# A change to a kernel

A Trainium2 kernel in raw Bass. Each change is traced through the code before it is run; then its result is given, and at the end why.

## The inputs

From the reference program:

~~~python
D_MODEL = 1024
BATCH = 1
SEQ = 256
DEPTH = 2
N_HEADS = 16
HEAD_DIM = D_MODEL // N_HEADS
N_MIXERS = 2
DILATED_GROUPS = ((128, 1), (512, 4), (2048, 16))
N_DIL_GROUPS = len(DILATED_GROUPS)
N_KV_HEADS = 4
Q_PER_KV = N_HEADS // N_KV_HEADS
Q_BLOCK = 128
GRID_W = 64
ROPE_THETA = 10000.0
D_FF = (7 * D_MODEL) // 2
N_EXPERTS = 8
TOP_K = 2
N_MOD = 6
EPS = 1e-6
NEG_INF = -1e30
kernel_name = 'hybrid_dilated_axial_moe_encoder'
_drawn_inputs = setup_inputs
def setup_inputs(seed: int = 0) -> dict:
    key = jax.random.key(seed)
    ks = jax.random.split(key, 18)
    f32 = jnp.float32
    D = D_MODEL
    def nrm(k, shape, fan_in):
        return jax.random.normal(k, shape, f32) * (fan_in ** -0.5)
    return {
        'x': jax.random.normal(ks[0], (BATCH, SEQ, D), f32),
        'c': jax.random.normal(ks[1], (BATCH, D), f32),
        'mod_w': nrm(ks[2], (DEPTH, D, N_MOD * D), D),
        'mod_b': 0.02 * jax.random.normal(ks[3], (DEPTH, N_MOD * D), f32),
        'norm_g': 1.0 + 0.02 * jax.random.normal(ks[4], (DEPTH, 4, D), f32),
        'l0_w_in': nrm(ks[5], (D, N_DIL_GROUPS * 3 * D), D),
        'l0_w_out': nrm(ks[6], (D, D), D),
        'l0_ffn_w_gate': nrm(ks[7], (D, D_FF), D),
        'l0_ffn_w_up': nrm(ks[8], (D, D_FF), D),
        'l0_ffn_w_down': nrm(ks[9], (D_FF, D), D_FF),
        'l1_w_in': nrm(ks[10], (D, D + 2 * N_KV_HEADS * HEAD_DIM), D),
        'l1_q_norm_g': 1.0 + 0.02 * jax.random.normal(ks[11], (HEAD_DIM,), f32),
        'l1_k_norm_g': 1.0 + 0.02 * jax.random.normal(ks[12], (HEAD_DIM,), f32),
        'l1_w_out': nrm(ks[13], (D, D), D),
        'l1_router_w': nrm(ks[14], (D, N_EXPERTS), D),
        'l1_exp_w_gate': nrm(ks[15], (N_EXPERTS, D, D_FF), D),
        'l1_exp_w_up': nrm(ks[16], (N_EXPERTS, D, D_FF), D),
        'l1_exp_w_down': nrm(ks[17], (N_EXPERTS, D_FF, D), D_FF),
    }
def setup_inputs(seed=0):
    import zlib
    import numpy as np
    out = dict(_drawn_inputs(seed))
    spreads = {}
    factors = {'l1_q_norm_g': 3.654, 'l1_k_norm_g': 3.653}
    for name, (base, spread) in spreads.items():
        noise = np.random.default_rng([zlib.crc32(name.encode()), seed]).standard_normal(out[name].shape)
        drawn = base * np.exp(spread * noise) if base else spread * noise
        out[name] = __import__('jax').numpy.asarray(drawn.astype(out[name].dtype))
    for name, factor in factors.items():
        out[name] = (out[name] * factor).astype(out[name].dtype)
    return out
~~~

## The kernel

This version passes the check below. Parts that the changes do not touch are left out, as marked.

~~~python
from contextlib import ExitStack
import numpy as np
import concourse.bass as bass
from concourse import mybir
F32 = mybir.dt.float32
F32R = mybir.dt.float32r
BF16 = mybir.dt.bfloat16
I32 = mybir.dt.int32
ALU = mybir.AluOpType
ACT = mybir.ActivationFunctionType
AX = mybir.AxisListType.X
DGE_RING = 3072
# ... lines 13 to 18 left out
P = 128
D = 1024
T = 256
NT = T // P
KC = D // P
NH = 16
DH = D // NH
# ... lines 26 to 29 left out
FF = 3584
NE = 8
NEXTRA = 3
NPASS = NE + NEXTRA
# ... lines 34 to 36 left out
BANK = 512
RAW = 6
SPL = 3
# ... lines 40 to 42 left out
N_QKV_HALF = NG * 3 * 2
M_WO0 = M_QKV + 2 * N_QKV_HALF
M_FFN = M_WO0 + 4
NHALF = FF // 256
M_IN1 = M_FFN + 3 * NHALF
N_IN1 = 6
V_FFN = 8
M_WO1 = M_IN1 + N_IN1
# ... lines 51 to 57 stand in the diff
    c = np.zeros((P, NCONST), np.float32)
    c[:, C_ID:C_ID + P] = np.eye(P)
    c[:, C_ONE:C_ONE + P] = 1.0
    c[:, C_UP:C_UP + P] = np.triu(np.ones((P, P)), 1)
    c[:, C_IOTA:C_IOTA + P] = np.arange(P)
    c[:, C_DESC:C_DESC + NE] = NE - np.arange(NE)
    c[:, C_EI:C_EI + NE] = np.arange(NE)
    q = DH // 4
    freq = (np.float32(10000.0) ** (-np.arange(q, dtype=np.float32) / q)).astype(np.float32)
    for tt in range(NT):
        t = tt * P + np.arange(P)
        for n, pos in enumerate((t // GRID_W, t % GRID_W)):
# ... lines 70 to 76 left out
        for g, dil in enumerate(DILATIONS):
# ... lines 78 to 81 left out
def slope(h):
    return float(np.exp2(np.float32(-8.0 * (h + 1) / NH)))
def build(nc, dram, out):
    ctx = ExitStack()
    with ctx:
        def sb(name, shape, dt=F32):
            return ctx.enter_context(nc.sbuf_tensor(name, shape, dt))
        def sem(name):
            return ctx.enter_context(nc.semaphore(name))
# ... lines 91 to 93 left out
        mraw = [sb(f"mraw{i}", [P, D]) for i in range(MRAW)]
# ... lines 95 to 134 left out
        hhi = sb("hhi", [P, BANK], F32R)
        hlo = sb("hlo", [P, BANK], F32R)
        yacc = arena[:, 4096:6144].rearrange("p (t c) -> p t c", t=NT)
        ye = arena[:, 6144:7168]
        xg = arena[:, 7168:8192].rearrange("p (k t) -> p k t", k=KC)
        Sel = arena[:, 8192:8448].rearrange("p (t s) -> p t s", t=NT)
        Sg = arena[:, 8448:8704].rearrange("p (t s) -> p t s", t=NT)
        SgT = arena[:, 8704:8960]
# ... lines 143 to 145 left out
        cur = sb("cur", [P, 8])
        warm = sb("warm", [P, 1])
        idf = sb("idf", [P, 16])
        ids = sb("ids", [1, 16], I32)
# ... lines 150 to 158 left out
        ident = cst[:, C_ID:C_ID + P]
        ones = cst[:, C_ONE:C_ONE + P]
        upper = cst[:, C_UP:C_UP + P]
        iota = cst[:, C_IOTA:C_IOTA + P]
        ps = ctx.enter_context(nc.psum_tensor("ps", [P, 8 * BANK], F32))
        def bank(b, a=0, z=BANK):
            return ps[:, b * BANK + a:b * BANK + z]
# ... lines 166 to 172 left out
        w_used = sem("w_used")
# ... lines 174 to 191 left out
        alo_done = sem("alo_done")
# ... lines 193 to 195 left out
        gb_done = sem("gb_done")
# ... lines 197 to 211 left out
        silu_done = sem("silu_done")
        h_ready = sem("h_ready")
        t_done = sem("t_done")
        hhi_done = sem("hhi_done")
        hlo_done = sem("hlo_done")
# ... lines 217 to 221 left out
        e_gate = sem("e_gate")
        counted = sem("counted")
        routed = sem("routed")
# ... lines 225 to 228 left out
        selT_e = sem("selT_e")
        gath = sem("gath")
        xg_done = sem("xg_done")
        ye_done = sem("ye_done")
        scat = sem("scat")
        y_add = sem("y_add")
# ... lines 235 to 249 left out
        def _(sp):
            def fetch(s, rr, src, dims):
                waits(sp, lo_done, s - RAW + 1 + 6 * rr)
                k, n = dims
                sp.dma_start(raw[s % RAW][:, :].rearrange("p (k n) -> p k n", k=k), src).then_inc(landed[s % RAW], 16)
            def columns(w, c0, n=256):
                return w[:, bass.ds(c0, n)].rearrange("(k p) c -> p k c", p=P)
            def rows_of(w, r0, n=256):
                return w[bass.ds(r0, n), :].rearrange("(k p) c -> p k c", p=P)
            w_in = dram["l0_w_in"]
            def qkv_group(half, g, rr):
                for n in range(3):
                    for c in range(2):
                        fetch(M_QKV + n * 2 + c, rr, columns(w_in, half * 512 + g * 3 * D + n * D + c * 256),
                              (KC, 256))
            sp.wait_ge(mod_used, 13)
            qkv_group(0, 0, 0)
            sp.dma_start(cst[:, C_DIST:NCONST], dram["consts"][:, C_DIST:NCONST]).then_inc(dist_landed, 16)
            with sp.Fori(1, NG) as g:
                qkv_group(0, g, g)
            with sp.Fori(0, NG) as g:
                qkv_group(1, g, g + NG)
            for k in range(4):
                fetch(M_WO0 + k, 0, rows_of(dram["l0_w_out"], 256 * k), (2, D))
            def gate_up(h, s, rr):
                fetch(s, rr, columns(dram["l0_ffn_w_gate"], h * 256), (KC, 256))
                fetch(s + 1, rr, columns(dram["l0_ffn_w_up"], h * 256), (KC, 256))
            def down(h, s, rr):
                fetch(s, rr, rows_of(dram["l0_ffn_w_down"], h * 256), (2, D))
            gate_up(0, M_FFN, 0)
            with sp.Fori(0, (NHALF - 2) // 2) as i:
                for k in range(2):
                    gate_up(2 * i + k + 1, M_FFN + 2 + 3 * k, i)
                    down(2 * i + k, M_FFN + 4 + 3 * k, i)
            gate_up(NHALF - 1, M_FFN + 3 * NHALF - 4, 0)
            down(NHALF - 2, M_FFN + 3 * NHALF - 2, 0)
            down(NHALF - 1, M_FFN + 3 * NHALF - 1, 0)
            for k in range(N_IN1):
                fetch(M_IN1 + k, 0, columns(dram["l1_w_in"], 256 * k), (KC, 256))
            for k in range(4):
                fetch(M_WO1 + k, 0, rows_of(dram["l1_w_out"], 256 * k), (2, D))
# ... lines 291 to 318 stand in the diff
        @block.gpsimd
        def _(pool):
            def fetch_vector(layer, v):
                for kc in range(KC):
                    waits(pool, mod_used, 48 * layer + 8 * v + kc - MRAW + 1)
                    src = dram["mod_w"][layer, kc * P:(kc + 1) * P, bass.ds(v * D, D)]
                    pool.dma_start(mraw[kc % MRAW][:, :], src).then_inc(mod_landed[kc % MRAW], 16)
            fetch_vector(0, 0)
            with pool.Fori(1, 6) as v:
                fetch_vector(0, v)
            with pool.Fori(0, 6) as v:
                fetch_vector(1, v)
        @block.scalar
        def _(act):
            def high(s, rr=0):
                act.wait_ge(landed[s % RAW], 16 * (s // RAW + 1) + 16 * rr)
                waits(act, w_used, s - SPL + 1 + 6 * rr)
                act.activation(whi[s % SPL][:, :], raw[s % RAW][:, :], ACT.Copy).then_inc(hi_done, 1)
            def squares(c, srcs, wait_for=None):
                act.activation(warm[:, :], ones[:, 0:1], ACT.Sqrt)
# ... lines 339 to 345 left out
            def modulated(k, split=True):
# ... lines 347 to 354 left out
                if split:
                    for q in range(4):
# ... lines 357 to 360 left out
                        act.activation(ahi[:, 2 * q:2 * q + 2, :], ht[:, 2 * q:2 * q + 2, :],
                                       ACT.Copy).then_inc(ahi_done, 1)
            def gate_row(k):
                act.wait_ge(gbp_done, k + 1)
                act.activation(gb[:, :], ps[:, 4 * BANK:6 * BANK], ACT.Copy).then_inc(gb_done, 1)
# ... lines 366 to 375 left out
            act.activation(ccol[:, :], vcol[:, 64:72], ACT.Silu).then_inc(c_act, 1)
# ... lines 377 to 381 left out
            with act.Fori(0, 2) as half:
                for k in range(N_QKV_HALF):
                    g, n, c = k // 6, k // 2 % 3, k % 2
                    act.wait_ge(w_used, k + 1 + N_QKV_HALF * half)
# ... lines 386 to 395 left out
                for t in range(20):
# ... lines 397 to 400 left out
                    if 2 <= t <= 17:
                        u = t - 2
                        act.wait_ge(pt_done, 16 * half + u + 1)
                        act.activation(PT[:, u % 2, 0:BANK], bank(4), ACT.Copy).then_inc(pte_a, 1)
                    if t >= 7 and t % 4 == 3:
                        jp = t // 4 - 1
                        act.wait_ge(pv_done, 16 * half + 4 * jp + 4)
                        act.activation(oT[:, bass.ds(half * 4 + jp, 1), :].rearrange("p a t -> p (a t)"),
                                       bank(6 + jp % 2, 0, T), ACT.Copy).then_inc(o_done, 1)
            def mixer_out(at, m, sub, pairs):
                for q in range(4):
                    act.wait_ge(o_done, pairs - 6 + 2 * q)
                    act.activation(ahi[:, 2 * q:2 * q + 2, :], oT[:, 2 * q:2 * q + 2, :],
                                   ACT.Copy).then_inc(ahi_done, 1)
# ... lines 415 to 427 left out
            def silu(f, used):
                act.wait_ge(w_used, used)
                waits(act, h_ready, f)
                act.activation(sgl, bank(4), ACT.Silu).then_inc(silu_done, 1)
            def hidden_high(f):
                act.wait_ge(t_done, f + 1)
                act.activation(hhi[:, :], bank(6), ACT.Copy).then_inc(hhi_done, 1)
# ... lines 435 to 453 left out
            for k in range(N_IN1):
                act.wait_ge(w_used, M_IN1 + k + 1)
# ... lines 456 to 459 left out
                act.activation(qkv[:, :, k * 256:k * 256 + 256], bank(k % 2).rearrange("p (t c) -> p t c", t=NT),
                               ACT.Copy).then_inc(in1_evac, 1)
                high(M_IN1 + k + SPL)
# ... lines 463 to 465 left out
            for q in range(6):
                act.wait_ge(pt_done, 32 + q + 1)
                src = bank(4 + q % 2)
                if q < 4:
                    ins = act.activation(QT1[:, 2 * q:2 * q + 2, :], src, ACT.Copy, scale=float(DH) ** -0.5)
                else:
                    ins = act.activation(KT1[:, 2 * q - 8:2 * q - 6, :], src, ACT.Copy)
                ins.then_inc(q1_evac, 1)
            for t in range(20):
# ... lines 475 to 480 left out
                                             accum_out=den[:, 2 * u + r:2 * u + r + 1])
                    ins.then_inc(e_done, 1)
                if t >= 5 and t % 2:
                    i = (t - 5) // 2
                    act.wait_ge(pv_done, 32 + 2 * i + 2)
                    act.activation(oT[:, i, :], bank(6 + i % 2, 0, T), ACT.Copy).then_inc(o_done, 1)
            mixer_out(4, M_WO1, 2, 16)
            before_channel(2)
# ... lines 489 to 530 stand in the diff
            def ready(s, rr=0):
                pe.wait_ge(lo_done, s + 1 + 6 * rr)
            def products(dst, stat, mov, start, stop):
                pe.matmul(dst, stat[0], mov[0], start=start, stop=False, skip_group_check=True)
                pe.matmul(dst, stat[0], mov[1], start=False, stop=False, skip_group_check=True)
                return pe.matmul(dst, stat[1], mov[0], start=False, stop=stop, skip_group_check=True)
            def act_T(kc, a, z):
                return ahi[:, kc, a:z], alo[:, kc, a:z]
            def weights(s, a, z):
                return whi[s % SPL][:, a:z], wlo[s % SPL][:, a:z]
            def tokens_by_columns(b, s, rr=0, stage=None):
                ready(s, rr)
                for tt in range(NT):
                    for kc in range(KC):
                        if stage is not None and tt == 0 and kc % 2 == 0:
                            pe.wait_ge(alo_done, 4 * stage + kc // 2 + 1)
                        ins = products(bank(b, tt * 256, tt * 256 + 256), act_T(kc, tt * P, tt * P + P),
                                       weights(s, kc * 256, kc * 256 + 256), kc == 0, kc == KC - 1)
                ins.then_inc(w_used, 1)
            def columns_by_tokens(b, s, rr=0, stage=None):
                ready(s, rr)
                for c in range(2):
                    for kc in range(KC):
                        if stage is not None and c == 0 and kc % 2 == 0:
                            pe.wait_ge(alo_done, 4 * stage + kc // 2 + 1)
                        ins = products(bank(b, c * T, c * T + T), weights(s, kc * 256 + c * P, kc * 256 + c * P + P),
                                       act_T(kc, 0, T), kc == 0, kc == KC - 1)
                ins.then_inc(w_used, 1)
# ... lines 559 to 577 left out
            def spread_gate(sub):
                pe.wait_ge(dg_done, sub + 1)
                for kc in range(KC):
                    ins = pe.matmul(ps[:, 4 * BANK + kc * P:4 * BANK + (kc + 1) * P], ones, dg[:, kc * P:(kc + 1) * P],
                                    start=True, stop=True)
                ins.then_inc(gbp_done, 1)
            pe.wait_ge(vectors, VECTORS)
            pe.transpose(bank(4, 0, 72), rows[0:72, 0, :], ident[0:72, 0:72])
            pe.transpose(bank(4, 128, 224), rows[0:96, 1, :], ident[0:96, 0:96]).then_inc(turned, 1)
# ... lines 587 to 644 left out
            def mixer_out(k, m, sub):
                for j in range(4):
                    pe.wait_ge(alo_done, 4 * k + j + 1)
# ... lines 648 to 659 left out
                    ins.then_inc(w_used, 1)
            mixer_out(1, M_WO0, 0)
            transpose_stream(1, lambda: pe.wait_ge(xn_done, 4))
            def open_banks(n):
                for b in range(n):
                    pe.matmul(bank(b), zb[:, 0:P], zb[:, :], start=True, stop=False, skip_group_check=True)
            def hidden_T(f, dense):
                pe.wait_ge(h_ready, f + 1)
                for fc in range(4):
                    at = (fc % 2 * 256 + fc // 2 * P) if dense else fc * P
                    ins = pe.transpose(bank(6, fc * P, fc * P + P), hsb[:, at:at + P], ident)
                ins.then_inc(t_done, 1)
            def down_tile(f, s, rr, fc0, dense, last=False):
                if fc0 == 0:
                    pe.wait_ge(hlo_done, f + 1)
                ready(s, rr)
                for tt in range(NT if dense else 1):
                    for n in range(2):
                        for k in range(2):
                            fc = (2 * k + tt) if dense else fc0 + k
                            ins = products(bank(2 * tt + n), (hhi[:, fc * P:fc * P + P], hlo[:, fc * P:fc * P + P]),
                                           weights(s, k * D + n * BANK, k * D + n * BANK + BANK), False, last and k == 1)
                    if dense and last and tt == 0:
                        ins.then_inc(first_out, 1)
                ins.then_inc(w_used, 1)
            def dense_step(f, s, rr, V=None):
                pe.wait_ge(silu_done, f)
# ... lines 687 to 731 left out
            for t in range(19):
# ... lines 733 to 745 left out
                if t >= 3:
# ... lines 747 to 750 left out
                    for r in range(2):
                        for tk in range(NT):
                            at = D + NKV * DH + i // 2 * DH
                            ins = pe.matmul(ps[64 * r:64 * r + DH, (6 + i % 2) * BANK + tt * P:
                                               (6 + i % 2) * BANK + tt * P + P],
# ... lines 756 to 759 left out
            def logits_part(q):
                for kc in (2 * q, 2 * q + 1):
                    for tt in range(NT):
                        ins = pe.matmul(bank(6 + tt, 0, NE), ht[:, kc, tt * P:tt * P + P], rw[:, kc, :],
                                        start=(kc == 0), stop=(kc == KC - 1))
# ... lines 765 to 771 left out
            mask = [rt[:, R["mask"] + tt * NE:R["mask"] + tt * NE + NE] for tt in range(NT)]
            for at, first, second in ((0, ones, ones), (NE, upper, None), (2 * NE, ones, upper)):
                pe.matmul(bank(5, at, at + NE), first, mask[0], start=True, stop=second is None)
                if second is not None:
                    ins = pe.matmul(bank(5, at, at + NE), second, mask[1], start=False, stop=True)
            ins.then_inc(counted, 1)
            def gather(p):
                pe.wait_ge(sel_done, p + 1)
                for kc in range(KC):
                    for tt in range(NT):
                        ins = pe.matmul(ps[:, 2 * BANK + kc * P:2 * BANK + (kc + 1) * P], xo[:, tt, kc * P:(kc + 1) * P],
                                        Sel[:, tt, :], start=(tt == 0), stop=(tt == 1))
                    if kc % 4 == 3:
                        ins.then_inc(gath, 1)
            def expert_tiles(b, s, rr):
                for k in range(2):
                    ready(s + k, rr)
                    for kk in range(4):
                        kc = 4 * k + kk
# ... lines 791 to 838 stand in the diff
                dve.wait_ge(hi_done, s + 1 + 6 * rr)
                waits(dve, w_used, s - SPL + 1 + 6 * rr)
                dve.tensor_tensor(wlo[s % SPL][:, :], raw[s % RAW][:, :], whi[s % SPL][:, :].bitcast(F32),
                                  ALU.subtract).then_inc(lo_done, 1)
            def mod_tile(V, kc):
                dve.wait_ge(mod_landed[kc % MRAW], 16 * (2 * V + kc // MRAW + 1))
                src, c = mraw[kc % MRAW][:, :], ccol[:, kc:kc + 1]
                if kc == 0:
                    waits(dve, colsum, V)
                    dve.tensor_scalar(acc[:, :], src, c, None, ALU.mult).then_inc(mod_used, 1)
                else:
                    dve.wait_ge(mod_used, 8 * V + kc)
                    dve.scalar_tensor_tensor(acc[:, :], src, c, acc[:, :], ALU.mult, ALU.add).then_inc(mod_used, 1)
            def mod_store(V, b=7):
                dve.wait_ge(colsum, V + 1)
                dve.tensor_tensor(mcol[:, bass.ds(V, 1), :].rearrange("p a k -> p (a k)"), bank(b, 0, KC),
                                  bcol[:, bass.ds(V * KC, KC)], ALU.add).then_inc(mcol_done, 1)
            def root(c):
                dve.wait_ge(sq_done, 2 * (c + 1))
                dve.tensor_scalar(rms[:, c, :], ss[:, c, :], 1.0 / D, EPS, ALU.mult, ALU.add).then_inc(rs_done, 1)
# ... lines 859 to 861 left out
            def modulation(k):
                dve.wait_ge(mcol_done, k // 2 * 6 + k % 2 * 3 + 2)
                dve.scalar_tensor_tensor(acol[:, k, :], scale_of(k), 1.0, norm_of(k, 0), ALU.add,
# ... lines 865 to 879 left out
            def low_stationary(k):
                for q in range(4):
                    dve.wait_ge(ahi_done, 4 * k + q + 1)
                    dve.tensor_tensor(alo[:, 2 * q:2 * q + 2, :], ht[:, 2 * q:2 * q + 2, :],
                                      ahi[:, 2 * q:2 * q + 2, :].bitcast(F32), ALU.subtract).then_inc(alo_done, 1)
            def diagonals(sub):
                dve.wait_ge(mcol_done, sub // 2 * 6 + sub % 2 * 3 + 3)
                dve.tensor_tensor(gcol[:, sub, :], gate_of(sub), norm_of(sub, 1), ALU.mult).then_inc(gcol_done, 1)
                dve.wait_ge(gcol_done, sub + 1)
                for kc in range(KC):
                    ins = dve.tensor_scalar(dg[:, kc * P:(kc + 1) * P], ident, gcol[:, sub, kc:kc + 1], None, ALU.mult)
                ins.then_inc(dg_done, 1)
            def residual(c, sub, ys):
                root(c)
                dve.wait_ge(gb_done, sub + 1)
# ... lines 895 to 897 left out
                for tt in range(NT):
                    dve.wait_ge(post_t, 2 * sub + tt + 1)
                    dve.tensor_tensor(xs[:, tt, :], xs[:, tt, :], xo[:, tt, :], ALU.add).then_inc(x_new, 1)
# ... lines 901 to 919 left out
            with dve.Fori(0, 2) as half:
# ... lines 921 to 932 left out
                for t in range(19):
                    if t < 16:
# ... lines 935 to 939 left out
                        dve.scalar_tensor_tensor(SB[:, u % 3, :], cst[:, at:at + NG * T], -slope(j),
                                                 ps[:, 2 * (u % 2) * BANK:2 * (u % 2) * BANK + NG * T],
                                                 ALU.mult, ALU.add).then_inc(sb_done, 1)
# ... lines 943 to 953 left out
                    if 2 <= t <= 17:
                        u = t - 2
                        dve.wait_ge(pt_done, 16 * half + u + 1)
                        dve.tensor_copy(PT[:, u % 2, BANK:NG * T], bank(5, 0, NG * T - BANK)).then_inc(pte_v, 1)
# ... lines 958 to 960 left out
            def mixer_out(k, m, c, sub):
                for q in range(4):
                    dve.wait_ge(ahi_done, 4 * k + q + 1)
                    dve.tensor_tensor(alo[:, 2 * q:2 * q + 2, :], oT[:, 2 * q:2 * q + 2, :],
                                      ahi[:, 2 * q:2 * q + 2, :].bitcast(F32), ALU.subtract).then_inc(alo_done, 1)
# ... lines 966 to 977 left out
            def hidden(f, used):
                dve.wait_ge(silu_done, f + 1)
                dve.wait_ge(w_used, used)
                dve.tensor_tensor(hsb, sgl, bank(5), ALU.mult).then_inc(h_ready, 1)
            def hidden_low(f):
                dve.wait_ge(hhi_done, f + 1)
                dve.tensor_tensor(hlo[:, :], bank(6), hhi[:, :].bitcast(F32), ALU.subtract).then_inc(hlo_done, 1)
# ... lines 985 to 1078 left out
            dve.memset(ye, 0.0).then_inc(ye_done, 1)
            dve.memset(SgT, 0.0).then_inc(selT_e, 1)
# ... lines 1081 to 1086 left out
            def slots(v):
                for tt in range(NT):
                    ins = dve.tensor_scalar(Sel[:, tt, :], iota, v[tt], None, ALU.is_equal)
                ins.then_inc(sel_done, 1)
            made = [0]
            def routing(ins):
                made[0] += 1
                ins.then_inc(route, 1)
                dve.wait_ge(route, made[0])
# ... lines 1096 to 1101 left out
            def over_tiles(v):
                return v.unsqueeze(1).broadcast_to([P, NT, NE])
            desc = cst[:, C_DESC:C_DESC + NE]
            dve.wait_ge(logits, 1)
            routing(dve.tensor_copy(r3("L"), ps[:, 6 * BANK:8 * BANK].rearrange("p (t c) -> p t c", t=NT)[:, :, 0:NE]))
            for src, mx, fx, oh in (("L", R_M1, R_F, "oh1"), ("l2", R_M2, R_F2, "oh2")):
                routing(dve.tensor_reduce(per_tile(mx), r3(src), AX, ALU.max))
                routing(dve.tensor_tensor(r3("eq"), r3(src), spread(per_tile(mx)), ALU.is_equal))
                routing(dve.tensor_tensor(r3("cand"), r3("eq"), over_tiles(desc), ALU.mult))
                routing(dve.tensor_reduce(per_tile(fx), r3("cand"), AX, ALU.max))
                routing(dve.tensor_tensor(r3(oh), over_tiles(desc), spread(per_tile(fx)), ALU.is_equal))
                if oh == "oh1":
                    routing(dve.scalar_tensor_tensor(rt[:, R["l2"]:R["l2"] + 16], rt[:, R["oh1"]:R["oh1"] + 16], -BIG,
                                                     rt[:, R["L"]:R["L"] + 16], ALU.mult, ALU.add))
            routing(dve.tensor_tensor(r3("mask"), r3("oh1"), r3("oh2"), ALU.add))
            assert made[0] == R_CHOSEN
            routing(dve.tensor_tensor(per_tile(R_D), per_tile(R_M2), per_tile(R_M1), ALU.subtract))
            assert made[0] == R_DIFF
            dve.wait_ge(counted, 1)
            routing(dve.scalar_tensor_tensor(rt[:, R["rank"]:R["rank"] + 16], bank(5, NE, 3 * NE), 1.0,
                                             rt[:, R["mask"]:R["mask"] + 16], ALU.add, ALU.mult))
            routing(dve.tensor_scalar(rt[:, R["rank"]:R["rank"] + 16], rt[:, R["rank"]:R["rank"] + 16], -1.0, None, ALU.add))
            slots([rt[:, R["rank"] + tt * NE:R["rank"] + tt * NE + 1] for tt in range(NT)])
            dve.wait_ge(e_gate, 1)
            routing(dve.tensor_scalar(per_tile(R_G2), per_tile(R_E), 1.0, None, ALU.add))
            routing(dve.reciprocal(per_tile(R_G1), per_tile(R_G2)))
            routing(dve.tensor_tensor(per_tile(R_G2), per_tile(R_E), per_tile(R_G1), ALU.mult))
            routing(dve.tensor_tensor(r3("gate"), r3("oh1"), spread(per_tile(R_G1)), ALU.mult))
            routing(dve.tensor_tensor(r3("gt2"), r3("oh2"), spread(per_tile(R_G2)), ALU.mult))
            routing(dve.tensor_tensor(r3("gate"), r3("gate"), r3("gt2"), ALU.add))
            ovf, cum = rt[:, R_OVF:R_OVF + NE], rt[:, R_CUM:R_CUM + NE]
            other = rt[:, R_CUM + NE:R_CUM + 2 * NE]
            routing(dve.tensor_scalar(ovf, bank(5, 0, NE), float(P), None, ALU.is_gt))
            a, b = ovf, cum
            for d in (1, 2, 4):
                routing(dve.tensor_copy(b, a))
# ... lines 1138 to 1144 stand in the diff
            routing(dve.memset(idf[:, NPASS:NPASS + 1], 0.0))
            routing(dve.tensor_copy(idf[:, 0:NE], cst[:, C_EI:C_EI + NE]))
            for name, at in (("rank", 0), ("gate", 2)):
                routing(dve.tensor_copy(tab[:, 0:NE, at:at + 2].rearrange("p e t -> p t e"), r3(name)))
            sel = rt[:, R["eq"]:R["eq"] + NE]
            for x in range(NEXTRA):
                routing(dve.scalar_tensor_tensor(sel, before, float(x), ovf, ALU.is_equal, ALU.mult))
                routing(dve.tensor_tensor(rt[:, R["cand"]:R["cand"] + NE], sel, cst[:, C_EI:C_EI + NE], ALU.mult))
                routing(dve.tensor_reduce(idf[:, NE + x:NE + x + 1], rt[:, R["cand"]:R["cand"] + NE], AX, ALU.add))
                for name, at in (("rank", 0), ("gate", 2)):
                    routing(dve.tensor_tensor(r3("tmp"), r3(name), over_tiles(sel), ALU.mult))
                    if at:
                        routing(dve.tensor_reduce(tab[:, NE + x, at:at + 2], r3("tmp"), AX, ALU.add))
                    else:
                        routing(dve.tensor_reduce(per_tile(R_F), r3("tmp"), AX, ALU.add))
# ... lines 1160 to 1209 stand in the diff
        "l1_exp_w_down"]
def kernel(**inputs):
    import concourse.bacc as bacc
    from concourse.bass_utils import run_bass_kernel_spmd
    nc = bacc.Bacc("TRN2", target_bir_lowering=False, num_devices=1, dynamic_dma_scratch_size=DGE_RING)
    arrays = {name: np.ascontiguousarray(inputs[name]) for name in _INS}
    arrays["consts"] = constants()
    dram = {name: nc.dram_tensor(name, a.shape, mybir.dt.from_np(a.dtype), kind="ExternalInput").ap()
            for name, a in arrays.items()}
    out = nc.dram_tensor("out", (1, T, D), F32, kind="ExternalOutput").ap()
# ... lines 1220 to 1222 left out
~~~

## The check

Each version is built for the chip and then run in the instruction-level simulator with its race detector on. The run must end, and the outputs must be finite and agree with the reference within bounds. A version can fail by a data race, a semaphore race, a deadlock, NaN or inf, wrong values, a read of memory that it has not written, or a refusal by the build. The simulator fills memory that was never written with NaN and refuses most reads of bytes that still belong to an earlier tile. The race detector takes semaphore waits and drains, with what follows from them, as order. Queue order serves between TensorE's matmuls and transposes, except in the row-tile case below; on another engine it does not order a compute instruction's write after an earlier compute instruction's read, whatever the distance. It also counts as data races, when nothing orders them, two engines on one PSUM bank and 32-partition quadrant, reads included; two matmuls from different row tiles of one tiling mode into one bank and quadrant; and two Pool instructions in which different Q7 cores both read or both write the same 16 partitions, the cores being counted from each operand's start partition. A wait on an engine's compute instruction covers its earlier compute instructions. Most reads of SBUF or PSUM bytes last written under another tensor's name are refused, padding included.

## Change 1, to the kernel above

~~~diff
--- before.py
+++ after.py
@@ -51,7 +51,8 @@
 M_MOE = M_WO1 + 4
 NF = FF // 512
 N_PASS = 6 * NF
-SCATTER_BANKS = (2, 3, 7, 5)
+SCATTER_BANKS = (2, 3)
+LAST = NPASS + 1
 C_ID, C_ONE, C_UP, C_IOTA, C_DESC, C_EI, C_COS, C_SIN, C_DIST = 0, 128, 256, 384, 512, 520, 528, 656, 784
 NCONST = C_DIST + NT * NG * T
 def constants():
@@ -291,28 +292,42 @@
             def expert_half(name, e, k, c0):
                 return dram[name][bass.ds(e, 1), 512 * k:512 * k + 512, bass.ds(c0, 512)].rearrange(
                     "a (k p) c -> p (a k) c", p=P)
-            def e_gate_up(e, i, s, rr):
-                for w, name in enumerate(("l1_exp_w_gate", "l1_exp_w_up")):
-                    for k in range(2):
-                        fetch(s + 2 * w + k, rr, expert_half(name, e, k, i * 512), (4, 512))
             def e_down(e, i, s, rr):
                 for k in range(2):
                     fetch(s + k, rr, dram["l1_exp_w_down"][bass.ds(e, 1), bass.ds(i * 512 + 256 * k, 256), :]
                           .rearrange("a (k p) c -> p (a k) c", p=P), (2, D))
-            def expert_pass(e, rr):
-                e_gate_up(e, 0, M_MOE, rr)
-                with sp.Fori(1, NF) as i:
-                    e_gate_up(e, i, M_MOE + 4, rr + i - 1)
-                    e_down(e, i - 1, M_MOE + 8, rr + i - 1)
-                e_down(e, NF - 1, M_MOE + N_PASS - 2, rr)
-            expert_pass(0, 0)
+            def e_gate(e, i, s, rr):
+                for k in range(2):
+                    fetch(s + k, rr, expert_half("l1_exp_w_gate", e, k, i * 512), (4, 512))
+            def e_up(e, i, s, rr):
+                for k in range(2):
+                    fetch(s + k, rr, expert_half("l1_exp_w_up", e, k, i * 512), (4, 512))
+            def expert_tiles(e, rr, following):
+                for i in range(1, NF):
+                    s = M_MOE + 4 + 6 * (i - 1)
+                    if i > 1:
+                        e_gate(e, i, s, rr)
+                    e_up(e, i, s + 2, rr)
+                    e_down(e, i - 1, s + 4, rr)
+                s = M_MOE + 4 + 6 * (NF - 1)
+                if following is None:
+                    e_down(e, NF - 1, s, rr)
+                else:
+                    e_gate(following, 0, s, rr)
+                    e_up(following, 0, s + 2, rr)
+                    e_down(e, NF - 1, s + 4, rr)
+                    e_gate(following, 1, s + 6, rr)
+            e_gate(0, 0, M_MOE, 0)
+            e_up(0, 0, M_MOE + 2, 0)
+            e_gate(0, 1, M_MOE + 4, 0)
             sp.wait_ge(routed, 1)
-            npass = sp.value_load(ids[0:1, NPASS + 1:NPASS + 2], min_val=NE, max_val=NPASS)
-            with sp.Fori(1, npass) as p:
+            last = sp.value_load(ids[0:1, LAST:LAST + 1], min_val=NE - 1, max_val=NPASS - 1)
+            with sp.Fori(0, last) as p:
                 e = sp.value_load(ids[0:1, bass.ds(p, 1)], min_val=0, max_val=NE - 1)
-                expert_pass(e, NF * p)
-            for k in range(SPL):
-                fetch(M_MOE + k, NF * npass, expert_half("l1_exp_w_gate", 0, 0, 0), (4, 512))
+                following = sp.value_load(ids[0:1, bass.ds(p + 1, 1)], min_val=0, max_val=NE - 1)
+                expert_tiles(e, NF * p, following)
+            e = sp.value_load(ids[0:1, bass.ds(last, 1)], min_val=0, max_val=NE - 1)
+            expert_tiles(e, NF * last, None)
             sp.wait_ge(x_new, 8)
             sp.dma_start(out.rearrange("b (t p) d -> p (b t) d", p=P), xs[:, :, :]).then_inc(stored, 16)
             sp.wait_ge(stored, 16)
@@ -489,42 +504,58 @@
             modulated(3, split=False)
             act.wait_ge(route, R_DIFF)
             act.activation(rt[:, R_E:R_E + 2], rt[:, R_D:R_D + 2], ACT.Exp).then_inc(e_gate, 1)
-            def gathered(p):
-                for kc in range(KC):
-                    if kc % 4 == 0:
-                        act.wait_ge(gath, 2 * p + kc // 4 + 1)
+            def gathered(p, half):
+                act.wait_ge(gath, 2 * p + half + 1)
+                for kc in range(4 * half, 4 * half + 4):
                     ins = act.activation(xg[:, kc, :], ps[:, 2 * BANK + kc * P:2 * BANK + (kc + 1) * P], ACT.Identity,
                                          bias=shift_of(3)[:, kc:kc + 1], scale=acol[:, 3, kc:kc + 1])
-                ins.then_inc(xg_done, 1)
+                if half:
+                    ins.then_inc(xg_done, 1)
             def gathered_high(p):
                 act.wait_ge(xg_done, p + 1)
                 act.activation(ahi[:, :, 0:P], xg, ACT.Copy).then_inc(ahi_done, 1)
-            def expert_step(f, s, rr, first):
+            def expert_step(f, s, rr, tiles, gather_next=None):
                 high(s + SPL, rr)
                 silu(f, s + 2 + 6 * rr)
                 high(s + 1 + SPL, rr)
-                if not first:
-                    hidden_high(f - 1)
-                for j in range(2, 4 if first else 6):
+                hidden_high(f - 1)
+                high(s + 2 + SPL, rr)
+                if gather_next is not None:
+                    act.wait_ge(w_used, s + 4 + 6 * rr)
+                    gathered_high(gather_next)
+                for j in range(3, tiles):
                     high(s + j + SPL, rr)
-            gathered(0)
+            def expert_pass(p, final):
+                f, rr = NHALF + NF * p, NF * p
+                for i in range(1, NF):
+                    tiles = 5 if final and i == NF - 1 else 6
+                    expert_step(f + i, M_MOE + 4 + 6 * (i - 1), rr, tiles,
+                                p + 1 if not final and i == NF - 1 else None)
+                    if not final and i in (4, 5):
+                        gathered(p + 1, i - 4)
+                if final:
+                    hidden_high(f + NF - 1)
+                    gate_row(3)
+                    act.wait_ge(w_used, M_MOE + N_PASS * (p + 1))
+                else:
+                    expert_step(f + NF, M_MOE + 4 + 6 * (NF - 1), rr, 6)
+                    act.wait_ge(w_used, M_MOE + 4 + N_PASS * (p + 1))
+                act.activation(ye, ps[:, 0:2 * BANK], ACT.Copy).then_inc(ye_done, 1)
+            for q in range(2):
+                gathered(0, q)
             gathered_high(0)
+            high(M_MOE + SPL)
+            silu(NHALF, M_MOE + 2)
+            for j in range(1, 4):
+                high(M_MOE + j + SPL)
             act.wait_ge(routed, 1)
-            npass = act.value_load(ids[0:1, NPASS + 1:NPASS + 2], min_val=NE, max_val=NPASS)
-            with act.Fori(0, npass) as p:
-                expert_step(NHALF + NF * p, M_MOE, NF * p, True)
-                gathered(p + 1)
-                with act.Fori(1, NF) as i:
-                    expert_step(NHALF + NF * p + i, M_MOE + 4, NF * p + i - 1, False)
-                hidden_high(NHALF + NF * p + NF - 1)
-                act.wait_ge(w_used, M_MOE + N_PASS * p + N_PASS - 4)
-                gathered_high(p + 1)
-                for j in range(2):
-                    high(M_MOE + N_PASS - 2 + j + SPL, NF * p)
-                act.wait_ge(w_used, M_MOE + N_PASS * (p + 1))
-                act.activation(ye, ps[:, 0:2 * BANK], ACT.Copy).then_inc(ye_done, 1)
-            gate_row(3)
-            act.wait_ge(y_add, 5 + 4 * npass)
+            last = act.value_load(ids[0:1, LAST:LAST + 1], min_val=NE - 1, max_val=NPASS - 1)
+            with act.Fori(0, last) as p:
+                act.activation(warm[:, :], ones[:, 0:1], ACT.Silu)
+                expert_pass(p, False)
+            act.activation(warm[:, :], ones[:, 0:1], ACT.Silu)
+            expert_pass(last, True)
+            act.wait_ge(y_add, 9 + 4 * last)
             squares(7, [yacc[:, tt, :] for tt in range(NT)])
         @block.tensor
         def _(pe):
@@ -791,48 +822,76 @@
                         ins = products(bank(b), act_T(kc, 0, P), weights(s + k, kk * BANK, kk * BANK + BANK),
                                        kc == 0, kc == KC - 1)
                     ins.then_inc(w_used, 1)
-            def scatter(p):
+            def scatter(p, tt):
                 pe.wait_ge(ye_done, p + 1)
                 pe.wait_ge(selT_e, p + 1)
-                for n in range(4):
-                    pe.matmul(bank(SCATTER_BANKS[n]), SgT[:, n // 2 * P:n // 2 * P + P],
-                              ye[:, n % 2 * BANK:n % 2 * BANK + BANK], start=True, stop=True).then_inc(scat, 1)
-            gather(0)
-            pe.wait_ge(routed, 1)
-            npass = pe.value_load(ids[0:1, NPASS + 1:NPASS + 2], min_val=NE, max_val=NPASS)
-            with pe.Fori(0, npass) as p:
-                rr = NF * p
-                f = NHALF + NF * p
-                pe.wait_ge(alo_done, 20 + p + 1)
-                pe.wait_ge(silu_done, f)
-                pe.wait_ge(selT_e, p + 1)
-                expert_tiles(4, M_MOE, rr)
-                pe.wait_ge(h_ready, f)
-                pe.wait_ge(y_add, 4 * p + 1)
-                expert_tiles(5, M_MOE + 2, rr)
-                gather(p + 1)
-                pe.wait_ge(ye_done, p + 1)
-                open_banks(2)
-                with pe.Fori(1, NF) as i:
-                    pe.wait_ge(silu_done, f + i)
-                    expert_tiles(4, M_MOE + 4, rr + i - 1)
-                    hidden_T(f + i - 1, False)
-                    expert_tiles(5, M_MOE + 6, rr + i - 1)
-                    down_tile(f + i - 1, M_MOE + 8, rr + i - 1, 0, False)
-                    down_tile(f + i - 1, M_MOE + 9, rr + i - 1, 2, False)
-                hidden_T(f + NF - 1, False)
-                scatter(p)
+                if tt:
+                    pe.wait_ge(y_add, 4 * p + 3)
+                for n in range(2):
+                    pe.matmul(bank(SCATTER_BANKS[n]), SgT[:, tt * P:tt * P + P],
+                              ye[:, n * BANK:n * BANK + BANK], start=True, stop=True).then_inc(scat, 1)
+            def turn_gates(p):
                 pe.wait_ge(sg_done, p + 1)
                 for tt in range(NT):
-                    ins = pe.transpose(bank(4, tt * P, tt * P + P), Sg[:, tt, :], ident)
+                    ins = pe.transpose(bank(7, tt * P, tt * P + P), Sg[:, tt, :], ident)
                 ins.then_inc(selT, 1)
-                down_tile(f + NF - 1, M_MOE + N_PASS - 2, rr, 0, False)
-                down_tile(f + NF - 1, M_MOE + N_PASS - 1, rr, 2, False, last=True)
-            pe.wait_ge(y_add, 4 * npass + 1)
-            pe.wait_ge(selT_e, npass + 1)
-            spread_gate(3)
-            pe.wait_ge(gb_done, 4)
-            scatter(npass)
+            def gates(f, s, rr):
+                pe.wait_ge(silu_done, f)
+                expert_tiles(4, s, rr)
+            def ups(f, s, rr):
+                pe.wait_ge(h_ready, f)
+                expert_tiles(5, s, rr)
+            def downs(f, s, rr, first, last):
+                pe.wait_ge(hlo_done, f + 1)
+                for k in range(2):
+                    ready(s + k, rr)
+                    for n in range(2):
+                        for kk in range(2):
+                            fc = 2 * k + kk
+                            ins = products(bank(n), (hhi[:, fc * P:fc * P + P], hlo[:, fc * P:fc * P + P]),
+                                           weights(s + k, kk * D + n * BANK, kk * D + n * BANK + BANK),
+                                           first and fc == 0, last and fc == 3)
+                    ins.then_inc(w_used, 1)
+            def expert_pass(p, final):
+                f, rr = NHALF + NF * p, NF * p
+                for i in range(1, NF):
+                    s = M_MOE + 4 + 6 * (i - 1)
+                    gates(f + i, s, rr)
+                    hidden_T(f + i - 1, False)
+                    if i in (1, 2):
+                        scatter(p, i - 1)
+                    if i == 3:
+                        turn_gates(p)
+                    if i == 4 and not final:
+                        pe.wait_ge(y_add, 4 * p + 5)
+                        gather(p + 1)
+                    ups(f + i, s + 2, rr)
+                    if i == 1:
+                        pe.wait_ge(ye_done, p + 1)
+                    downs(f + i - 1, s + 4, rr, i == 1, False)
+                s = M_MOE + 4 + 6 * (NF - 1)
+                if final:
+                    hidden_T(f + NF - 1, False)
+                    spread_gate(3)
+                    downs(f + NF - 1, s, rr, False, True)
+                else:
+                    pe.wait_ge(alo_done, 20 + p + 2)
+                    gates(f + NF, s, rr)
+                    hidden_T(f + NF - 1, False)
+                    ups(f + NF, s + 2, rr)
+                    downs(f + NF - 1, s + 4, rr, False, True)
+            gather(0)
+            pe.wait_ge(alo_done, 21)
+            gates(NHALF, M_MOE, 0)
+            ups(NHALF, M_MOE + 2, 0)
+            pe.wait_ge(routed, 1)
+            last = pe.value_load(ids[0:1, LAST:LAST + 1], min_val=NE - 1, max_val=NPASS - 1)
+            with pe.Fori(0, last) as p:
+                expert_pass(p, False)
+            expert_pass(last, True)
+            pe.wait_ge(y_add, 4 * last + 5)
+            for tt in range(NT):
+                scatter(last + 1, tt)
         @block.vector
         def _(dve):
             def low(s, rr=0):
@@ -1138,7 +1197,7 @@
                 routing(dve.tensor_tensor(b[:, d:NE], a[:, d:NE], a[:, 0:NE - d], ALU.add))
                 a, b = b, (other if b is cum else cum)
             total = a[:, NE - 1:NE]
-            routing(dve.tensor_scalar(idf[:, NPASS + 1:NPASS + 2], total, float(NE), None, ALU.add))
+            routing(dve.tensor_scalar(idf[:, LAST:LAST + 1], total, float(NE - 1), None, ALU.add))
             routing(dve.tensor_tensor(b, a, ovf, ALU.subtract))
             before = b
             routing(dve.memset(tab[:, :, :], -1.0))
@@ -1160,50 +1219,64 @@
                         routing(dve.tensor_scalar(tab[:, NE + x, 0:2], per_tile(R_F), -float(P), None, ALU.add))
             dve.tensor_copy(ids[0:1, 0:NPASS + 2], idf[0:1, 0:NPASS + 2]).then_inc(routed, 1)
             dve.wait_ge(routed, 1)
-            npass = dve.value_load(ids[0:1, NPASS + 1:NPASS + 2], min_val=NE, max_val=NPASS)
-            def add_scattered(p):
-                dve.wait_ge(y_add, 1 + 4 * p)
-                for n in range(4):
-                    dve.wait_ge(scat, 4 * p + n + 1)
-                    part = yacc[:, n // 2, n % 2 * BANK:n % 2 * BANK + BANK]
+            last = dve.value_load(ids[0:1, LAST:LAST + 1], min_val=NE - 1, max_val=NPASS - 1)
+            def add_scattered(p, tt):
+                dve.wait_ge(y_add, 1 + 4 * p + 2 * tt)
+                for n in range(2):
+                    dve.wait_ge(scat, 4 * p + 2 * tt + n + 1)
+                    part = yacc[:, tt, n * BANK:n * BANK + BANK]
                     dve.tensor_tensor(part, part, bank(SCATTER_BANKS[n]), ALU.add).then_inc(y_add, 1)
             def gathered_low(p):
                 dve.wait_ge(ahi_done, 20 + p + 1)
                 dve.tensor_tensor(alo[:, :, 0:P], xg, ahi[:, :, 0:P].bitcast(F32), ALU.subtract).then_inc(alo_done, 1)
-            gathered_low(0)
-            dve.memset(yacc, 0.0).then_inc(y_add, 1)
-            diagonals(3)
-            with dve.Fori(0, npass) as p:
-                rr = NF * p
-                f = NHALF + NF * p
+            def choose_slots(p, final):
                 dve.tensor_copy(cur[:, :], tab[:, bass.ds(p, 2), :].rearrange("p a c -> p (a c)")).then_inc(cur_done, 1)
                 dve.wait_ge(cur_done, p + 1)
                 for tt in range(NT):
                     ins = dve.tensor_scalar(Sg[:, tt, :], iota, cur[:, tt:tt + 1], cur[:, 2 + tt:3 + tt],
                                             ALU.is_equal, ALU.mult)
                 ins.then_inc(sg_done, 1)
-                slots([cur[:, 4 + tt:5 + tt] for tt in range(NT)])
-                for k in range(3):
-                    low(M_MOE + k + SPL, rr)
-                hidden(f, M_MOE + 4 + 6 * rr)
-                low(M_MOE + 3 + SPL, rr)
-                with dve.Fori(1, NF) as i:
-                    s, q = M_MOE + 4, rr + i - 1
-                    low(s + SPL, q)
-                    low(s + 1 + SPL, q)
-                    hidden_low(f + i - 1)
-                    low(s + 2 + SPL, q)
-                    hidden(f + i, s + 4 + 6 * q)
-                    for k in range(3, 6):
-                        low(s + k + SPL, q)
-                hidden_low(f + NF - 1)
+                if not final:
+                    slots([cur[:, 4 + tt:5 + tt] for tt in range(NT)])
+            def expert_step(f, s, rr, tiles, aside=None, gather_next=None):
+                low(s + SPL, rr)
+                low(s + 1 + SPL, rr)
+                hidden_low(f - 1)
+                low(s + 2 + SPL, rr)
+                if aside:
+                    aside()
+                hidden(f, s + 4 + 6 * rr)
+                if gather_next is not None:
+                    gathered_low(gather_next)
+                for j in range(3, tiles):
+                    low(s + j + SPL, rr)
+            def turned_gates(p):
                 dve.wait_ge(selT, p + 1)
-                dve.tensor_copy(SgT, bank(4, 0, NT * P)).then_inc(selT_e, 1)
-                gathered_low(p + 1)
-                add_scattered(p)
-                for k in range(2):
-                    low(M_MOE + N_PASS - 2 + k + SPL, rr)
-            add_scattered(npass)
+                dve.tensor_copy(SgT, bank(7, 0, NT * P)).then_inc(selT_e, 1)
+            def expert_pass(p, final):
+                f, rr = NHALF + NF * p, NF * p
+                aside = {1: lambda: choose_slots(p, final), 2: lambda: add_scattered(p, 0),
+                         3: lambda: add_scattered(p, 1), 5: lambda: turned_gates(p)}
+                for i in range(1, NF):
+                    tiles = 5 if final and i == NF - 1 else 6
+                    expert_step(f + i, M_MOE + 4 + 6 * (i - 1), rr, tiles, aside.get(i),
+                                p + 1 if not final and i == NF - 1 else None)
+                if final:
+                    hidden_low(f + NF - 1)
+                else:
+                    expert_step(f + NF, M_MOE + 4 + 6 * (NF - 1), rr, 6)
+            gathered_low(0)
+            dve.memset(yacc, 0.0).then_inc(y_add, 1)
+            diagonals(3)
+            low(M_MOE + SPL)
+            hidden(NHALF, M_MOE + 4)
+            for j in range(1, 4):
+                low(M_MOE + j + SPL)
+            with dve.Fori(0, last) as p:
+                expert_pass(p, False)
+            expert_pass(last, True)
+            for tt in range(NT):
+                add_scattered(last + 1, tt)
             residual(7, 3, [yacc[:, tt, :] for tt in range(NT)])
 _INS = ["x", "c", "mod_w", "mod_b", "norm_g", "l0_w_in", "l0_w_out", "l0_ffn_w_gate", "l0_ffn_w_up", "l0_ffn_w_down",
         "l1_w_in", "l1_q_norm_g", "l1_k_norm_g", "l1_w_out", "l1_router_w", "l1_exp_w_gate", "l1_exp_w_up",
~~~

### Trace

1. The hunks in order.
- Constants: `SCATTER_BANKS` goes from four banks to (2, 3), and `LAST = NPASS + 1` = 12 is added.
- SP: the expert tile stream is reordered. Gate 0, up 0 and gate 1 are fetched before `routed`. Each pass fetches gate, up and down tiles and, except the final one, `following`'s first tiles around its own last down tiles. The three dummy fetches go.
- ACT: `gathered` works in halves. `expert_step` and `expert_pass` touch `w_used`, `hi_done`, `xg`, `ahi`, `ye` and bank 4. `gate_row(3)` moves into the final pass.
- PE: `scatter(p, tt)` works in two halves on banks 2 and 3, `turn_gates` uses bank 7, and there are new `gates`, `ups` and `downs`. `open_banks` is no longer called here.
- DVE routing: `idf[:, LAST]` holds total + 7.
- DVE passes: `add_scattered(p, tt)`, `choose_slots`, `turned_gates` and an `aside` at steps 1, 2, 3 and 5, touching `y_add`, `scat`, `sel_done`, `selT_e` and banks 2, 3, 5, 6 and 7.

2. Tile numbering on SP. NF = 7 and N_PASS = 42. Tiles M_MOE+0..3 are gate 0 and up 0. Step i uses s = M_MOE+4+6(i-1), so i=1 gives +4..+9 and i=6 gives +34..+39. The tail is +40..+45 plus the next gate at +46, +47, which is tile M_MOE+4 of the next pass. In the final pass the down tiles are +40, +41. Does ACT ask for tiles beyond those? With i=6 and `tiles` = 5, `high(s + j + SPL)` reaches +34+4+3 = +41. This closes: no missing fetch and no spare one.

3. Before `routed`, SP fetches M_MOE+0..+5; the last waits for `lo_done` ≥ M_MOE. ACT's `high(M_MOE + 3 + SPL)` needs tile +6, fetched only after `routed`. DVE raises `routed` without needing that high, so there is no cycle. With `last` = 7, the loop runs p = 0..6 and then pass 7, giving eight passes. `ids[p+1]` is at most `ids[last]`, inside the written 13 columns.

4. Banks 4 and 5 at the first tiles. Can `ups(NHALF, ...)` overwrite bank 5 while routing reads `bank(5, 0, NE)`? PE first passes `pe.wait_ge(alo_done, 21)`, and DVE raises that in `gathered_low(0)`, after waiting `routed`. That closes it.

5. Bank 7. Transposes in `turn_gates(p)` follow `scatter(p, ...)`, which waited `selT_e` ≥ p+1, so the copy of pass p-1 is finished. `SgT` is overwritten at DVE step 5 after `selT` ≥ p+1, and PE issued that transpose after both scatters. No hazard here.

6. PE, pass 0, step i=1 (s = M_MOE+4). The order is `gates(f+1)` (w_used M_MOE+6), `hidden_T(f)`, `scatter(0, 0)`, `ups` (M_MOE+8), `downs` (M_MOE+10). `scatter(0, 0)` waits `ye_done` ≥ 1 and `selT_e` ≥ 1, both met by the memsets. It raises `scat` to 2. Nothing blocks it.

7. PE, pass 0, step i=2 (s = M_MOE+10). `gates(f+2)` consumes tiles +10 and +11, so `w_used` = M_MOE+12. Then `hidden_T(f+1)` runs, and then `scatter(0, 1)`, where `if tt: pe.wait_ge(y_add, 4 * p + 3)` requires 3. Only after that does `ups(f + i, s + 2, rr)` consume tile +12. Who brings `y_add` to 3, and can that engine get there with `w_used` at M_MOE+12?

8. Increments of `y_add`: `dve.memset(yacc, 0.0).then_inc(y_add, 1)` gives 1, and `add_scattered(0, 0)` gives 2 and 3. The final ACT wait, 9 + 4·last = 1 + 4·(last+2), agrees with 1 as the base. So the value 3 depends on `add_scattered(0, 0)`, which is `aside` entry 2.

9. DVE, step i=2. `expert_step` runs `low(s + SPL)` (waits w_used M_MOE+11), `low(s + 1 + SPL)` (M_MOE+12), `hidden_low(f - 1)`, `low(s + 2 + SPL)`, and only then `if aside: aside()`. For tile M_MOE+15, `waits(dve, w_used, s - SPL + 1 + 6 * rr)` gives M_MOE+15-3+1 = M_MOE+13.

10. Is the offset of that count right? `silu(f, s + 2 + 6 * rr)` takes s+2 as "gates done", and `hidden(..., s + 4 + 6 * rr)` takes s+4 as "ups done". So M_MOE+13 is the first up tile, M_MOE+12, being consumed. Tile +15 shares split slot 15 % 3 = 12 % 3 with tile +12, so the wait is a real dependency. ACT's `high(s + 2 + SPL)` has the same wait, so `hi_done` for tile +15 does not arrive either.

11. The cycle is therefore: PE holds at `y_add` ≥ 3 ahead of `ups(f+2)`. DVE holds at `w_used` ≥ M_MOE+13 ahead of `add_scattered(0, 0)`. ACT holds at the same count in `high`. Could a different schedule release it? Each wait sits in its engine's own in-order stream, and every further instruction that raises `y_add` stands behind DVE's wait. PE can pull a weight load ahead, but the Trainium skill on the TensorE says matmuls stay in program order, so `ups` cannot overtake. The cycle follows to a hang in pass 0.

12. The remaining asides. At i=3, `turn_gates` needs `sg_done` from aside 1, already issued before. At i=4, `gather(p+1)` needs `y_add` 4p+5 from aside 3, whose low waits on step 3's up tile, issued earlier on PE. Aside 5 needs `selT` from PE step 3. These are one step apart and close. Only the pair `scatter(p, 1)` and aside 2 falls in the same step.

13. Other accesses. `Sel` is overwritten by `slots` in aside 1 after DVE waits on `w_used` counts raised after `gather(0)`. `xg` for p+1 is written only after `gath`, which PE raises beyond its `alo_done` wait for pass p. `downs` starts banks 0 and 1 with `first and fc == 0`, after `ye_done` ≥ p+1. No race shows there.

14. Weighing: the only fault found is certain on every schedule and is met at the second step of the first expert pass, before any output is stored. The forecast is a deadlock with PE waiting on `y_add` and DVE and ACT on `w_used`.

Verdict before the run: it deadlocks (chance of passing: 4 in 100).

### Result

The version deadlocked.

~~~text
DeadlockException: Deadlock detected!
simulate(): machine quiescent with 14 timeline(s) still parked — deadlock:
  Core 0: PE waits for DVE, DVE waits for ACT, ACT waits for PE.
  The program has branches, so an instruction said to be still to come may never run.
  Core 0: PE is stuck at I-5856 (Matmult, kernel.py:831): y_add (Sem176) is 1 and must be >= 3. DVE I-8656 (TensorTensor, kernel.py:1228) would add 1, but comes 4 instructions after I-8650, where DVE is stuck; 11 more instructions would add to it.
  Core 0: DVE is stuck at I-8650 (EventSemaphore, just before kernel.py:900): hi_done (Sem110) is 107 and must be >= 108. ACT I-1857 (Activation, kernel.py:351) adds 1 on each pass of its loop, and ACT is stuck in that loop at I-1913; 76 more instructions would add to it.
  Core 0: ACT is stuck at I-1913 (Activation, kernel.py:351): w_used (Sem112) is 104 and must be >= 105. PE I-5721 (Matmult, kernel.py:567) adds 1 on each pass of its loop, and PE is stuck in that loop at I-5856; 79 more instructions would add to it.
  Core 0: SP is stuck at I-9229 (FusedRegOps, just before kernel.py:255): lo_done (Sem111) is 107 and must be >= 108. DVE I-8582 (TensorTensor, kernel.py:900) adds 1 on each pass of its loop, and DVE is stuck in that loop at I-8650; 76 more instructi
~~~

## Trying a fix

Steps 7 to 11 found it: PE holds in `scatter(0, 1)` with `y_add` 1 of 3, ACT at `w_used` 104 of 105, which is M_MOE+13, DVE at `hi_done` 107 of 108. The second scatter must come one step after aside 2, still ahead of `turn_gates`.

~~~diff
--- before.py
+++ after.py
@@ -859,6 +859,6 @@
                     gates(f + i, s, rr)
                     hidden_T(f + i - 1, False)
-                    if i in (1, 2):
-                        scatter(p, i - 1)
+                    if i in (1, 3):
+                        scatter(p, i // 2)
                     if i == 3:
                         turn_gates(p)
~~~

At i=3 PE waits for `y_add` 4p+3 from aside 2, which needs only step 2's up tile, already issued. The scatter raises `scat` before step 3's `ups`, so aside 3 can run, and `gather(p + 1)` gets 4p+5 at i=4. `turn_gates` still follows both reads of `SgT`, and each count is unchanged. The remaining risk is a race or wrong value that the deadlock hid in later steps or passes; none shows in the printed lines. Chance of passing: 86 in 100.

The patched version passed the check.

The run confirms that the moved scatter ends the deadlock and that the check finds nothing behind it; the patched version was not run on a chip. The patch cures the fault. It gives up the one-step gap between the second scatter and `add_scattered(p, 1)`. "must come one step after aside 2" is too strong: behind `ups` in step 2 would also do. "needs only step 2's up tile" omits `scat` from step 1.

## Why change 1 failed

An increment that a wait needs must not stand behind work that the waiting engine has yet to issue. The rule comes from the code's waits and the message. Before the change, `scatter(p)` held no wait between its halves: four banks took the four products, and PE's wait on `y_add` asked only for the additions of the pass before. A chip would hang too: the Trainium skill on debugging hangs names unsatisfiable semaphore waits as a cause.

The trace in hindsight. Steps 7 to 10 decided it. Step 11 is false in "DVE holds at `w_used` ≥ M_MOE+13": DVE is held at its first wait in `low`, on `hi_done`; of the two, only ACT is held on `w_used`. Step 14 repeats it in "DVE and ACT on `w_used`". Step 12 is false in "These are one step apart": `choose_slots` at 1 and `turn_gates` at 3 are two apart, as are `turn_gates` at 3 and `turned_gates` at 5; the `gather` pair is one apart. The failing run stopped before it could test all of step 13's absence of races; the patched version, which leaves those lines as they are, passed with the race detector on.

To carry over. When work is interleaved into a pipelined step, place each engine's wait and the matching increment against the split-slot waits of the same step: an increment closes a cycle when it follows a `low` or `high` that waits for a tile to be consumed, and the waiting engine consumes that tile only behind its wait.
